# A change to a kernel

A Trainium2 kernel in raw Bass. Each change is traced through the code before it is run; then its result is given, and at the end why.

## The inputs

From the reference program:

~~~python
D_MODEL = 2048
BATCH = 1
SEQ = 256
DEPTH = 1
CHUNK = 64
Q_BLOCK = 128
ROPE_THETA = 500000.0
ROPE_FRACTION = 4
NORM_EPS = 1e-6
ATTN_HEAD_DIM = 128
ATTN_WIDTH = D_MODEL // 2
ATTN_HEADS = ATTN_WIDTH // ATTN_HEAD_DIM
ATTN_KV_HEADS = max(1, ATTN_HEADS // 4)
KV_WIDTH = ATTN_KV_HEADS * ATTN_HEAD_DIM
IDX_HEADS = 8
IDX_HEAD_DIM = 64
TOPK_MAX = 256
RWKV_HEAD_DIM = 64
RWKV_WIDTH = D_MODEL - ATTN_WIDTH
RWKV_HEADS = RWKV_WIDTH // RWKV_HEAD_DIM
DECAY_LORA = 64
ICLR_LORA = 64
GATE_LORA = 64
GN_EPS = 64e-5
MIX_WIDTH = ATTN_WIDTH + RWKV_WIDTH
D_FF = 5632
PROJ_SPLITS = (ATTN_WIDTH, KV_WIDTH, KV_WIDTH,
               IDX_HEADS * IDX_HEAD_DIM, IDX_HEAD_DIM, IDX_HEADS,
               RWKV_WIDTH, RWKV_WIDTH, RWKV_WIDTH,
               DECAY_LORA, ICLR_LORA, GATE_LORA)
PROJ_WIDTH = sum(PROJ_SPLITS)
kernel_name = 'hymba_dsa_rwkv7_macaron_block'
~~~

The reference program's inputs, by name, type and shape:

~~~text
x: float32 [1, 256, 2048]
ffn1_norm: float32 [1, 2048]
ffn1_w_gate: float32 [1, 2048, 5632]
ffn1_w_up: float32 [1, 2048, 5632]
ffn1_w_down: float32 [1, 5632, 2048]
mix_norm: float32 [1, 2048]
w_in: float32 [1, 2048, 5384]
w_out: float32 [1, 2048, 2048]
rwkv_mu_r: float32 [1, 1024]
rwkv_mu_k: float32 [1, 1024]
rwkv_mu_v: float32 [1, 1024]
rwkv_mu_w: float32 [1, 64]
rwkv_mu_a: float32 [1, 64]
rwkv_mu_g: float32 [1, 64]
rwkv_w0: float32 [1, 1024]
rwkv_w2: float32 [1, 64, 1024]
rwkv_a0: float32 [1, 1024]
rwkv_a2: float32 [1, 64, 1024]
rwkv_g2: float32 [1, 64, 1024]
rwkv_k_k: float32 [1, 1024]
rwkv_k_a: float32 [1, 1024]
rwkv_r_k: float32 [1, 16, 64]
rwkv_gn_gain: float32 [1, 1024]
rwkv_gn_bias: float32 [1, 1024]
ffn2_norm: float32 [1, 2048]
ffn2_w_gate: float32 [1, 2048, 5632]
ffn2_w_up: float32 [1, 2048, 5632]
ffn2_w_down: float32 [1, 5632, 2048]
final_norm: float32 [2048]
~~~

## The kernel

This version passes the check below. Parts that the changes do not touch are left out, as marked.

~~~python
from contextlib import ExitStack
import numpy as np
import concourse.bass as bass
from concourse import mybir
F32 = mybir.dt.float32
F32R = mybir.dt.float32r
ALU = mybir.AluOpType
ACT = mybir.ActivationFunctionType
AX = mybir.AxisListType
P = 128
D = 2048
S = 256
TB = S // P
F = 5632
COLS = 512
KD = D // P
# ... lines 17 to 19 left out
RW = 1024
NT = RW // P
SLOTS = 4
KT = 2
GD = KD // KT
GF = KF // KT
FC = F // COLS
DC = D // COLS
MIX_GROUPS = 11 * GD + DC * GD
AH = 8
KVW = 256
ATT_SCALE = float(P) ** -0.5
IDX_HEADS = 8
IDX_SCALE = (IDX_HEADS ** -0.5) * (64 ** -0.5)
TOPK = 64
TAKEN = -float(2.0 ** 127)
HIDDEN = -float(2.0 ** 126)
OFF = -1e30
RH = 16
C = 64
NCHUNK = S // C
# ... lines 41 to 69 left out
def build(nc, a, out):
    with ExitStack() as ctx:
# ... lines 72 to 81 left out
        raw = sb("raw", [P, SLOTS, KT, COLS])
        whi = sb("whi", [P, SLOTS, KT, COLS], F32R)
        wlo = sb("wlo", [P, SLOTS, KT, COLS], F32R)
        xh = sb("xh", [P, KD, S], F32R)
        xl = sb("xl", [P, KD, S], F32R)
        consts = sb("consts", [P, CONST_WIDTH])
        ident = consts[:, 0:128]
# ... lines 89 to 100 left out
        stage = sb("stage", [P, 2, TB, COLS])
        silu, act = stage[:, 0], stage[:, 1]
        fgain = stage[:, :, :, :].rearrange("p a b c -> p (a b c)")
        UNIT = NT * S * 4
        arena = sb("arena", [P, 11 * UNIT // 4])
        def at(name, shape, where, unit=0, plus=0, dt=F32):
            return nc.alloc_sbuf_tensor_at(name, shape, dt, offset=address[where.name] + unit * UNIT + plus)
        KB = 1024
        xs = at("xs", [P, TB, D], arena)
        hh = at("hh", [P, KF, S], arena, dt=F32R)
        hl = at("hl", [P, KF, S], arena, plus=KF * S * 4, dt=F32R)
        ar = at("ar", [P, 2, NT, S], arena, 0)
        kk, r = ar[:, 0, :, :], ar[:, 1, :, :]
        k, v = at("k", [P, NT, S], arena, 2), at("v", [P, NT, S], arena, 3)
        temp = at("temp", [P, 5, S], arena, 7)
        qk = at("qk", [P, 10, S], arena, plus=61 * KB)
        vals = at("vals", [P, TB, S], arena, plus=71 * KB)
        qi = at("qi", [P, 5, S], arena, plus=73 * KB)
        lora = at("lora", [P, 2, S], arena, plus=78 * KB)
# ... lines 120 to 131 stand in the diff
        lsum = at("lsum", [P, NT, S], arena, 5)
        pinv = at("pinv", [P, NT, S], arena, 5)
        bonus = at("bonus", [P, NT, S], arena, 5)
        iclr = at("iclr", [P, NT, S], arena, 6)
        gate = at("gate", [P, NT, S], xh, 1)
        hstat = at("hstat", [P, 3, S], stage, plus=4 * KB)
        ka1 = sb("ka1", [P, NT])
        pend = sb("pend", [P, NT * NCHUNK, 1])
        a_tok = at("a_tok", [P, TB, RW], arena, 3)
        v_tok = at("v_tok", [P, TB, RW], arena, 4)
        b_tok = at("b_tok", [P, TB, RW], arena, 0)
        k_tok = at("k_tok", [P, TB, RW], arena, 6)
        bx = at("bx", [P, 2 * RH, 2, C], whi)
        kx = at("kx", [P, 2 * RH, 2, C], wlo)
# ... lines 146 to 162 stand in the diff
        psB = pb("psB", [P, TB, COLS])
        psT = pb("psT", [P, 2 * COLS])
        psM = pb("psM", [P, 2 * COLS])
        pA, pB = (ps[:, :, :].rearrange("p b c -> p (b c)") for ps in (psA, psB))
        pT, pM = psT[:, :], psM[:, :]
        PER = 2 * GD
        m0 = FC * PER + DC * GF
        raw_landed = [sem(f"raw_landed{i}") for i in range(SLOTS)]
        hi_ready = sem("hi_ready")
# ... lines 172 to 196 left out
        round_full = sem("round_full")
# ... lines 198 to 204 left out
        def load_group(sp, src, base, n, per, j, ncol=COLS):
            g = base + j
            slot = g % SLOTS
            if not (isinstance(n, int) and g + n * per < SLOTS):
                sp.wait_ge(hi_ready, n * per + g - SLOTS + 1)
                sp.wait_ge(lo_ready, n * per + g - SLOTS + 1)
            sp.dma_start(raw[:, slot, :, 0:ncol], src).then_inc(raw_landed[slot], 16)
        def split_hi(base, n, per, j, ncol=COLS):
# ... lines 213 to 218 left out
            nc.scalar.copy(whi[:, slot, :, 0:ncol], raw[:, slot, :, 0:ncol]).then_inc(hi_ready, 1)
        def split_lo(base, n, per, j, ncol=COLS):
# ... lines 221 to 225 left out
            nc.vector.tensor_tensor(wlo[:, slot, :, 0:ncol], raw[:, slot, :, 0:ncol],
                                    whi[:, slot, :, 0:ncol].bitcast(F32), ALU.subtract).then_inc(lo_ready, 1)
        def wait_group(base, n, per, j):
            nc.tensor.wait_ge(lo_ready, n * per + base + j + 1)
        def project_tokens(ps, h, l, base, n, per, j, k0, first, last, ncol=COLS):
            wait_group(base, n, per, j)
            slot = (base + j) % SLOTS
            for t in range(KT):
                for tb in range(TB):
                    tok = slice(tb * P, tb * P + P)
# ... lines 236 to 242 left out
        def norm_act(f):
            if f == 0:
                nc.scalar.wait_ge(x_landed, 16)
            else:
                nc.scalar.wait_ge(x_added, DC * f)
            nc.scalar.activation(xs[:, 0, :], x[:, 0, :], ACT.Square, accum_out=ss[:, 0:1]).then_inc(square_ready, 1)
            nc.scalar.wait_ge(norm_step, 2 * f + 1)
            nc.scalar.activation(ss[:, 4:6], ss[:, 2:4], ACT.Sqrt).then_inc(root_ready, 1)
        def norm_dve(f):
            if f == 0:
                nc.vector.wait_ge(x_landed, 16)
            else:
                nc.vector.wait_ge(x_added, DC * f)
# ... lines 256 to 261 left out
            nc.vector.reciprocal(ss[:, 6:8], ss[:, 4:6]).then_inc(norm_step, 1)
# ... lines 263 to 267 left out
        def turn_norm(f):
            for q in range(KD // QK):
                nc.tensor.wait_ge(xs_ready, TB * (f + 1))
# ... lines 271 to 290 left out
        def norm_lo(f):
            for q in range(KD // QK):
                nc.vector.wait_ge(xh_ready, (KD // QK) * f + q + 1)
                ps = (psT, psM)[q % 2]
                for t in range(QK):
                    k = q * QK + t
                    g = f * KD + k
                    mm = nc.vector.scalar_tensor_tensor(xl[:, k, :], ps[:, t * S:t * S + S], pcol[:, g:g + 1],
# ... lines 299 to 434 left out
        def mix_load(sp):
            for j in range(GD):
                g = m0 + j
                slot = g % SLOTS
                sp.wait_ge(hi_ready, g - SLOTS + 1)
                sp.wait_ge(lo_ready, g - SLOTS + 1)
# ... lines 441 to 444 left out
            sp.wait_ge(x_added, DC)
            sp.dma_start(lora_w[0:64, :], a["rwkv_w2"]).then_inc(lora_landed, 16)
            sp.dma_start(lora_w[64:P, :], a["rwkv_a2"]).then_inc(lora_landed, 16)
            sp.dma_start(lora_g[0:64, :], a["rwkv_g2"]).then_inc(lora_landed, 16)
# ... lines 449 to 451 left out
        def out_load(sp, g0, g1):
            for g in range(g0, g1):
                c, j = g // GD, g % GD
                load_group(sp, rows(a["w_out"], j * KT)[:, :, c * COLS:(c + 1) * COLS], w0_out, 0, 0, g)
# ... lines 456 to 464 left out
        def project_small_tokens(ps, at, step, col, width, base, j, k0, first, last):
            slot = (base + j) % SLOTS
            for t in range(KT):
                for tb in range(TB):
                    tok = slice(tb * P, tb * P + P)
# ... lines 470 to 502 left out
        def tiles(ps):
            return ps[:, :].rearrange("p (t s) -> p t s", s=S)
        def in_out(c):
            nc.scalar.wait_ge(group_used, m0 + (c + 1) * GD)
            ps = (pA, pB)[c % 2]
            if c == 0:
# ... lines 509 to 511 left out
                last = nc.scalar.activation(widx[:, :, :], pA[:, 2 * S:2 * S + TB * IDX_HEADS]
                                            .rearrange("p (b h) -> p b h", b=TB), ACT.Copy, scale=IDX_SCALE)
            elif c < 7:
                half = 4 * ((c - 1) % 2)
                if c == 5:
                    full(nc.scalar, "bonus", 1)
                last = nc.scalar.copy((k, r, v)[(c - 1) // 2][:, half:half + 4, :], tiles(ps))
            elif c == 7:
                nc.scalar.copy(qk[:, 8:10, :], tiles(pB)[:, 0:2, :])
                last = nc.scalar.copy(vals[:, :, :], tiles(pB)[:, 2:4, :])
            elif c == 8:
                last = nc.scalar.copy(qi[:, 0:4, :], tiles(ps))
            else:
                last = nc.scalar.copy(qk[:, 4 * (c - 9):4 * (c - 8), :], tiles(ps))
            last.then_inc(in_read, 1)
# ... lines 527 to 544 stand in the diff
            if before[name, i]:
                nc.tensor.wait_ge(round_read[pair[name, i]], before[name, i])
            return PAIRS[pair[name, i]]
        def filled(mm):
            mm.then_inc(round_full, 1)
        def full(eng, name, i):
            eng.wait_ge(round_full, number[name, i] + 1)
            return PAIRS[pair[name, i]]
        def read(ins, name, i):
            ins.then_inc(round_read[pair[name, i]], 1)
        def stored(eng, name, i):
            eng.wait_ge(round_read[pair[name, i]], before[name, i] + 1)
        steps = {name: sem("done_" + name) for name in (
            "qi_roped", "q_roped", "score0_7", "max0", "max1", "exp0", "exp1", "prob0", "prob1",
            "att_hi0", "att_hi1", "lora_wa", "lora_g", "tanh", "gsig", "v1", "kk_sq", "kk_root", "kk_inv",
# ... lines 560 to 562 left out
        vector_step = sem("vector_step")
# ... lines 564 to 570 left out
        def need(eng, name):
            eng.wait_ge(steps[name], 1)
# ... lines 573 to 577 left out
        V, A, T = nc.vector, nc.scalar, nc.tensor
        def tt(out, a0, a1, op):
            return V.tensor_tensor(out, a0, a1, op)
        def vdone(ins, name):
            done(ins, name)
            after(name)
        def vread(ins, name, i):
            read(ins, name, i)
            stored(nc.vector, name, i)
        def adone(ins, name):
            done(ins, name)
            nc.scalar.wait_ge(steps[name], 1)
        def aread(ins, name, i):
            read(ins, name, i)
            stored(nc.scalar, name, i)
        def head_rows(h):
            return slice(64 * (h % 2), 64 * (h % 2) + 64)
        def rope(arr, swap_buf, cosv, sinv, rows_, nt, mask, tag):
            vdone(V.stream_shuffle(swap_buf, arr, mask), tag + "_swapped")
            cb = cosv.unsqueeze(1).to_broadcast([rows_, nt, S])
            sb_ = sinv.unsqueeze(1).to_broadcast([rows_, nt, S])
# ... lines 599 to 662 stand in the diff
            for i in range(2):
                ps = fill("idx", 2 * tb + i)
                for m in range(4):
                    h = 4 * i + m
                    at = (2 * (h % 2) + (h % 4) // 2) * S
# ... lines 668 to 701 stand in the diff
        def cols(name):
            c = 3 * KD + NT * _CHANNELS.index("rwkv_" + name)
            return pcol[:, c:c + NT]
        def chunks(arr):
            return arr[:, :, :].rearrange("p t (c s) -> p (t c) s", s=C)
        def lerp(arr, t0, n, tag, mus, rows_=P):
            part = arr[0:rows_, t0:t0 + n, :]
            diff = temp[0:rows_, 0:n, :]
            tt(diff[:, :, 1:S], part[:, :, 0:S - 1], part[:, :, 1:S], ALU.subtract)
            vdone(V.tensor_scalar(diff[:, :, 0:1], part[:, :, 0:1], -1.0, None, ALU.mult), tag + "_d")
            for t in range(n):
                last = V.scalar_tensor_tensor(part[:, t, :], diff[:, t, :], mus(t0 + t), part[:, t, :],
                                              ALU.mult, ALU.add)
            vdone(last, tag)
        def win_dve():
# ... lines 717 to 729 left out
            for t in range(NT):
                last = V.tensor_tensor_scan(lsum[:, t, :], keep, sw[:, t, :], 0.0, ALU.mult, ALU.add)
# ... lines 732 to 736 left out
            for t in range(NT):
                last = V.tensor_scalar(kk[:, t, :], k[:, t, :], col("k_k", t), None, ALU.mult)
# ... lines 739 to 751 left out
            for t in range(NT):
                last = V.tensor_scalar(ksq[:, t, :], iclr[:, t, :], col("k_a", t), ka1[:, t:t + 1],
# ... lines 754 to 763 left out
            for t in range(NT):
                last = V.scalar_tensor_tensor(ksq[:, t, :], r[:, t, :], col("r_k", t), k[:, t, :],
# ... lines 766 to 776 left out
            tt(a_dec[:, :, 1:C], a_dec[:, :, 1:C], chunks(pdec)[:, :, 0:C - 1], ALU.mult).then_inc(a_rest, 1)
# ... lines 778 to 805 left out
        def rope_heads(arr, swap_buf, tag):
            rope(arr, swap_buf, cos_q, sin_q, 32, arr.shape[1], [16 + i for i in range(16)] + list(range(16)), tag)
        def win_act():
# ... lines 809 to 813 left out
            def sigmoids(name, dst, bias, i):
                ps = full(A, name, i)
                for t in range(4):
                    last = A.activation(dst[:, 4 * i + t, :], tiles(ps)[:, t, :], ACT.Sigmoid,
                                        bias=col(bias, 4 * i + t))
# ... lines 819 to 844 left out
            for i in range(2):
                copy_tokens("at", a_tok, i)
            splits(78, NCH * GD)
            in_out(NCH - 1)
        def copy_tokens(name, dst, i):
            ps = full(A, name, i)
            aread(A.copy(dst[:, i, :], ps[:, :]), name, i)
        def rwkv_systems():
            for name, dst in (("bx", bx), ("kx", kx)):
                for i in range(4):
                    ps = full(V, name, i)
                    vread(tt(dst[:, 8 * i:8 * i + 8, :, :].rearrange("p j a t -> p j (a t)"),
                            ps[:, :].rearrange("p (j a) -> p j a", j=8),
                            mask2.unsqueeze(1).to_broadcast([P, 8, 2 * C]), ALU.mult), name, i)
# ... lines 859 to 871 stand in the diff
            for q in range(31):
                if q:
                    V.wait_ge(substituted, q)
                shape = [P, 31 - q, q + 1]
                tmp = subst[:, 0:(31 - q) * (q + 1)].rearrange("p (t s) -> p t s", s=q + 1)
                tt(tmp, nv[:, q, q + 1:32].unsqueeze(2).to_broadcast(shape),
                   tv[:, q, 0:q + 1].unsqueeze(1).to_broadcast(shape), ALU.mult).then_inc(multiplied, 1)
# ... lines 879 to 897 stand in the diff
                half, blk = c % 2, c // 2
                hp = slice(64 * half, 64 * half + 64)
                if c:
                    ps = full(V, "sa", c)
# ... lines 902 to 907 stand in the diff
                        vdone(tt(sdec[:, :, :], state[:, :, :], pend[:, c:32:4, :].to_broadcast([P, NT, C]),
                                ALU.mult), f"sdec{c}")
                    ps = full(V, "st", c)
                    s3 = ps[:, 0:COLS].rearrange("p (t v) -> p t v", v=C)
                    if c:
                        step = tt(state[:, :, :], sdec[:, :, :], s3, ALU.add)
                    else:
                        step = V.tensor_copy(state[:, :, :], s3)
                    vread(step, "st", c)
                if c:
                    need(V, f"y_intra{c}")
# ... lines 919 to 924 stand in the diff
                vread(V.scalar_tensor_tensor(yi, tiles(ps), -1.0 / C, yi, ALU.mult, ALU.add), "mean", i)
# ... lines 926 to 931 stand in the diff
            vdone(V.reciprocal(hstat[0:RH, 2, :], hstat[0:RH, 1, :]), "gn_inv")
            for i in range(2):
                ps = full(V, "vb", i)
                vread(tt(y[:, 4 * i:4 * i + 4, :], y[:, 4 * i:4 * i + 4, :], tiles(ps), ALU.mult), "vb", i)
            for i in range(2):
                stored(V, "vb", i)
            for t in range(NT):
                last = V.tensor_scalar(y[:, t, :], y[:, t, :], col("gn_gain", t), col("gn_bias", t),
                                       ALU.mult, ALU.add)
            vdone(last, "y_affine")
            for i in range(2):
                stored(V, "bonus", i)
            vdone(tt(y[:, :, :], y[:, :, :], bonus[:, :, :], ALU.add), "y_bonus")
            for i in range(2):
                stored(V, "g", i)
            vdone(tt(y[:, :, :], y[:, :, :], gate[:, :, :], ALU.mult), "y_gated")
            need(V, "mix_hi")
            vdone(tt(xl[:, NT:2 * NT, :], y[:, :, :], xh[:, NT:2 * NT, :].bitcast(F32), ALU.subtract), "mix_lo")
# ... lines 950 to 969 stand in the diff
                              ps[:, COLS:2 * COLS].rearrange("p (t s) -> p t s", s=C))
                if c:
# ... lines 972 to 977 stand in the diff
            adone(A.copy(xh[:, NT:2 * NT, :], y[:, :, :]), "mix_hi")
        def channel_rounds(name, lhs, rhs, width=S):
            for i in range(2):
                ps = fill(name, i)
                for t in range(4):
                    mm = T.matmul(ps[:, t * S:(t + 1) * S], lhs(4 * i + t), rhs, start=True, stop=True)
                filled(mm)
        def spread(name):
            for i in range(2):
                ps = fill(name, i)
                for t in range(4):
                    mm = T.matmul(ps[:, t * S:(t + 1) * S], to_channels[0:RH, 4 * i + t, :], hstat[0:RH, 2, :],
                                  start=True, stop=True)
                filled(mm)
        def head_sums(name, src):
# ... lines 993 to 1033 left out
        def systems_pe():
            T.wait_ge(in_read, NCH)
            for name, arr in (("bx", iclr), ("kx", k)):
                for i in range(4):
                    blk, par = i // 2, i % 2
                    hs = slice(64 * par, 64 * par + 64)
                    ps = fill(name, i)
                    for t in range(NT):
                        for half in range(2):
                            c = 2 * blk + half
                            mm = T.matmul(ps[64 * half:64 * half + 64, t * 2 * C:(t + 1) * 2 * C].rearrange(
                                              "p (a s) -> p a s", a=2),
                                          arr[hs, t, c * C:(c + 1) * C],
                                          ar[hs, :, t, c * C:(c + 1) * C],
# ... lines 1048 to 1058 stand in the diff
                stored(T, "vt", i)
            for i in range(4):
                stored(T, "kx", i)
            def by_chunk(name, lhs, rhs, extra=None):
                for blk in range(2):
                    ps = fill(name, blk)
                    for jj in range(RH):
                        for half in range(2):
                            hs = slice(64 * half, 64 * half + 64)
                            mm = T.matmul(ps[hs, jj * C:(jj + 1) * C], lhs(hs, blk, jj), rhs(hs, blk, jj),
                                          start=True, stop=True)
                    filled(mm)
            def hcol(jj):
                h = 2 * (jj % NT) + jj // NT
                return slice(h * C, h * C + C)
# ... lines 1074 to 1090 left out
            for i in range(2):
                stored(T, "m2", i)
                stored(T, "akv", i)
                stored(T, "at", i)
            by_chunk("sa0", lambda hs, b, jj: tt_all[hs, b * RH + jj, :], lambda hs, b, jj: akv[hs, b, jj * C:(jj + 1) * C])
            for blk in range(2):
                ps = fill("gt", blk)
                for half in range(2):
                    hs = slice(64 * half, 64 * half + 64)
                    for jj in range(RH):
                        par, t = jj // NT, jj % NT
                        mm = T.matmul(ps[64 * par:64 * par + 64, half * COLS + t * C:half * COLS + (t + 1) * C],
                                      a_tok[hs, blk, hcol(jj)], tt_all[hs, blk * RH + jj, :], start=True, stop=True)
                filled(mm)
            for i in range(2):
                stored(T, "gt", i)
# ... lines 1107 to 1112 stand in the diff
                if c:
                    stored(T, "st", c - 1)
                    ps = fill("sa", c)
                    for jj in range(RH):
                        par, t = jj // NT, jj % NT
                        ch = slice(64 * par, 64 * par + 64)
                        mm = T.matmul(ps[hs, jj * C:(jj + 1) * C],
                                      gt[ch, blk, half * COLS + t * C:half * COLS + (t + 1) * C], state[ch, t, :],
                                      start=True, stop=True)
                    filled(mm)
                ps = fill("ys", c)
                if c:
                    for jj in range(RH):
# ... lines 1126 to 1132 left out
                for jj in range(RH):
                    par, t = jj // NT, jj % NT
                    ch = slice(64 * par, 64 * par + 64)
                    out_ = ps[ch, COLS + t * C:COLS + (t + 1) * C]
                    j = blk * RH + jj
                    T.matmul(out_, sa[hs, jj * C:(jj + 1) * C], bx[hs, j, 1, :], start=True, stop=False)
                    mm = T.matmul(out_, v_tok[hs, blk, hcol(jj)], kx[hs, j, 1, :], start=False, stop=True)
                filled(mm)
                if c < NCHUNK - 1:
                    ps = fill("st", c)
                    for jj in range(RH):
                        par, t = jj // NT, jj % NT
                        ch = slice(64 * par, 64 * par + 64)
                        out_ = ps[ch, t * C:(t + 1) * C]
# ... lines 1147 to 1155 stand in the diff
            spread("vb")
        def mix_sp_dmas(eng):
            for i in range(4):
                stored(eng, "bx", i)
            for q in range(4):
                half = q % 2
                eng.dma_start(n_dram[q].rearrange("j s t -> s j t"),
# ... lines 1163 to 1170 stand in the diff
            eng.dma_start(t_dram[1].rearrange("q j s t -> (q j) (s t)"), tinv[:, :]).then_inc(inv_stored, 16)
            eng.wait_ge(inv_stored, 32)
            for q in range(4):
                half = q % 2
                eng.dma_start(tt_all[32 * q:32 * q + 32, :, 32 * half:32 * half + 32],
                              t_dram[0, q].rearrange("j s t -> s j t")).then_inc(inv_landed, 16)
                if half == 0:
                    eng.dma_start(t_plain[32 * q:32 * q + 32, :, :],
                                  t_dram[1, q].rearrange("j t s -> t j s")).then_inc(inv_landed, 16)
        def out_pe():
            need(T, "mix_lo")
            for i in range(TB):
                stored(T, "pv", i)
            for c in range(DC):
                if c >= 2:
                    T.wait_ge(x_added, DC + c - 1)
# ... lines 1187 to 1189 left out
        def out_act():
            for g in range(DC * GD):
                split_hi(w0_out, 0, 0, g)
        def out_dve():
            def add(c):
                V.wait_ge(group_used, w0_out + (c + 1) * GD)
                xc = x[:, :, c * COLS:(c + 1) * COLS]
                tt(xc, (psA, psB)[c % 2][:, :, :], xc, ALU.add).then_inc(x_added, 1)
            for g in range(DC * GD):
                split_lo(w0_out, 0, 0, g)
                if g > GD and g % GD == SLOTS - 1:
                    add(g // GD - 1)
            add(DC - 1)
# ... lines 1203 to 1209 stand in the diff
            norm_act(1)
# ... lines 1211 to 1217 stand in the diff
            for j in range(SLOTS):
                split_lo(m0, 0, 0, j, SMALL)
            norm_dve(1)
# ... lines 1221 to 1234 stand in the diff
        ffn1, ffn2 = a["ffn1"], a["ffn2"]
        base2 = FFN_GROUPS + MIX_GROUPS
        block = ctx.enter_context(nc.Block())
        @block.sync
        def _(sp):
            xv = a["x"].rearrange("(b p) d -> p b d", p=P)
            sp.dma_start(x[:, :, :], xv).then_inc(x_landed, 16)
            sp.dma_start(consts[:, :], a["consts"]).then_inc(const_landed, 16)
            n = 0
            for name in ("ffn1_norm", "mix_norm", "ffn2_norm"):
                sp.dma_start(prow[n:n + KD, :], a[name].rearrange("(k p) -> k p", p=P)).then_inc(const_landed, 16)
                n += KD
            for name in _CHANNELS:
                sp.dma_start(prow[n:n + NT, :], a[name].rearrange("(k p) -> k p", p=P)).then_inc(const_landed, 16)
# ... lines 1249 to 1255 left out
            sp.wait_ge(x_added, (3) * DC)
            sp.dma_start(fgain[:, :], a["final_norm"].rearrange("(o d) -> o d", o=1).to_broadcast([P, D]))\
                .then_inc(gain_landed, 16)
            sp.wait_ge(out_ready, TB)
            sp.dma_start(out.rearrange("(b p) d -> p b d", p=P), xs[:, :, :]).then_inc(out_stored, 16)
            sp.wait_ge(out_stored, 16)
        @block.scalar
        def _(act_engine):
# ... lines 1264 to 1276 left out
        def _(dve):
# ... lines 1278 to 1293 left out
            dve.wait_ge(xs_ready, TB * (4))
# ... lines 1295 to 1297 left out
        def _(pe):
            pe.wait_ge(const_landed, 16 * (8 + len(_CHANNELS)))
            nc.tensor.transpose(psM[:, 0:P], prow[:, :], ident)
            nc.tensor.transpose(psM[:, P:P + 2], prow2[:, :], ident[0:2, 0:2]).then_inc(params_turned, 1)
# ... lines 1302 to 1332 left out
~~~

## The check

Each version is built for the chip and then run in the instruction-level simulator with its race detector on. The run must end, and the outputs must be finite and agree with the reference within bounds. A version can fail by a data race, a semaphore race, a deadlock, NaN or inf, wrong values, a read of memory that it has not written, or a refusal by the build. The simulator fills memory that was never written with NaN and refuses most reads of bytes that still belong to an earlier tile. The race detector takes semaphore waits and drains, with what follows from them, as order. Queue order serves between TensorE's matmuls and transposes, except in the row-tile case below; on another engine it does not order a compute instruction's write after an earlier compute instruction's read, whatever the distance. It also counts as data races, when nothing orders them, two engines on one PSUM bank and 32-partition quadrant, reads included; two matmuls from different row tiles of one tiling mode into one bank and quadrant; and two Pool instructions in which different Q7 cores both read or both write the same 16 partitions, the cores being counted from each operand's start partition. A wait on an engine's compute instruction covers its earlier compute instructions. Most reads of SBUF or PSUM bytes last written under another tensor's name are refused, padding included.

## Change 1, to the kernel above

~~~diff
--- before.py
+++ after.py
@@ -120,12 +120,13 @@
         lora_w = at("lora_w", [P, RW], arena, plus=80 * KB)
         lora_g = at("lora_g", [P, RW], arena, plus=84 * KB)
         widx = sb("widx", [P, TB, IDX_HEADS])
-        att = at("att", [P, AH, S], raw, 0)
-        relu = at("relu", [P, IDX_HEADS, S], raw, 1)
+        att = (at("att0", [P, AH, P], raw, 1, 4 * KB), at("att1", [P, AH, S], raw, 0))
+        turned = at("turned", [P, AH, S], raw, 0)
+        relu = (at("relu0", [P, IDX_HEADS, P], stage, 0), at("relu1", [P, IDX_HEADS, S], raw, 0))
         prob_t = at("prob_t", [P, TB, AH, P], xl, 1)
         score = at("score", [P, TB, S], arena, 7)
         top8 = at("top8", [P, 8], arena, 7, 2 * KB)
-        top = at("top", [P, 3 * AH], arena, 7, 2 * KB + 64)
+        top = [at(f"top{i}", [P, 3 * AH], arena, 7, 2 * KB + 64 + 96 * i) for i in range(TB)]
         ksq = at("ksq", [P, NT, S], arena, 3)
         sw = at("sw", [P, NT, S], arena, 4)
         pdec = at("pdec", [P, NT, S], arena, 4)
@@ -146,17 +147,17 @@
         tt_all = at("tt_all", [P, 2 * RH, C], arena, 2)
         nsys = at("nsys", [P, 1024], arena, 10)
         tinv = at("tinv", [P, 1024], arena, 10, 4 * KB)
-        subst = at("subst", [P, 1024], arena, 8)
-        t_plain = at("t_plain", [P, 2 * RH, 32], arena, 8, 4 * KB)
-        xm = at("xm", [P, 2 * RH, 32], arena, 9)
-        sa = at("sa", [P, RW], arena, 9, 4 * KB)
-        akv = at("akv", [P, TB, RW], arena, 7)
-        sa0 = at("sa0", [P, TB, RW], xl, 1)
-        gt = at("gt", [P, TB, RW], stage)
+        subst = at("subst", [P, 1024], stage, 0, 4 * KB)
+        t_plain = at("t_plain", [P, 2 * RH, 32], raw, 1)
+        xm = at("xm", [P, 2 * RH, 32], arena, 9, KB)
+        akv = at("akv", [P, TB, RW], xl, 1)
+        sa0 = at("sa0", [P, TB, RW], stage)
+        gt = at("gt", [P, TB, RW], arena, 3)
         state = at("state", [P, NT, C], arena, 10)
         sdec = at("sdec", [P, NT, C], arena, 10, 2 * KB)
-        y = at("y", [P, NT, S], arena, 7)
-        ysq = at("ysq", [P, NT, S], arena, 8)
+        sa = at("sa", [P, RW], arena, 10, 4 * KB)
+        y = at("y", [P, NT, S], arena, 2)
+        ysq = at("ysq", [P, NT, S], arena, 3)
         n_dram = nc.dram_tensor("n_dram", [4, 2 * RH, 32, 32], F32, kind="Internal").ap()
         t_dram = nc.dram_tensor("t_dram", [2, 4, 2 * RH, 32, 32], F32, kind="Internal").ap()
         psA = pb("psA", [P, TB, COLS])
@@ -527,18 +528,18 @@
         PAIRS = (pA, pB, pT, pM)
         early = [("z", 0), ("z", 1), ("za", 0), ("za", 1), ("kn", 0), ("kb", 0), ("kb", 1), ("bonus", 0), ("bonus", 1),
                  ("vt", 0), ("vt", 1), ("at", 0), ("at", 1)]
-        names = [("bx", i) for i in range(4)] + [("kx", i) for i in range(4)]
-        names += [("idx", 0), ("idx", 1), ("bt", 0), ("bt", 1), ("kt", 0), ("kt", 1), ("g", 0), ("g", 1),
-                  ("idx", 2), ("idx", 3), ("qk", 0), ("pt", 0), ("pv", 0),
-                  ("qk", 1), ("qk", 2), ("pt", 1), ("pt", 2), ("pv", 1)]
-        names += [("akv", 0), ("akv", 1), ("m1", 0), ("m1", 1), ("m2", 0), ("m2", 1), ("sa0", 0), ("sa0", 1),
-                  ("gt", 0), ("gt", 1)]
-        for c in range(NCHUNK):
-            names += [("sa", c)] * (c > 0) + [("ys", c)] + [("st", c)] * (c < NCHUNK - 1)
-        names += [("mean", 0), ("mean", 1), ("var", 0), ("vb", 0), ("vb", 1)]
-        number = {name: n for n, name in enumerate(early + names)}
+        by_turns = [("bx", i) for i in range(4)] + [("kx", i) for i in range(4)]
+        by_turns += [("idx", 0), ("idx", 1), ("g", 0), ("g", 1), ("bt", 0), ("bt", 1), ("kt", 0), ("kt", 1),
+                     ("idx", 2), ("idx", 3), ("akv", 0), ("akv", 1), ("m1", 0), ("m1", 1), ("m2", 0), ("m2", 1),
+                     ("sa0", 0), ("sa0", 1), ("gt", 0), ("gt", 1)]
+        late = [("qk", 0, 0), ("qk", 1, 1), ("ys", 0, 2), ("st", 0, 3), ("qk", 2, 0),
+                ("sa", 1, 2), ("ys", 1, 3), ("st", 1, 2), ("pt", 0, 1), ("sa", 2, 3), ("ys", 2, 2), ("st", 2, 3),
+                ("pv", 0, 0), ("sa", 3, 2), ("ys", 3, 3), ("pt", 1, 1), ("pt", 2, 0),
+                ("mean", 0, 2), ("mean", 1, 3), ("pv", 1, 1), ("var", 0, 2), ("vb", 0, 0), ("vb", 1, 3)]
+        number = {name: n for n, name in enumerate(early + by_turns + [(name, i) for name, i, _ in late])}
         pair = {name: 2 + n % 2 for n, name in enumerate(early)}
-        pair.update({name: n % 4 for n, name in enumerate(names)})
+        pair.update({name: n % 4 for n, name in enumerate(by_turns)})
+        pair.update({(name, i): p for name, i, p in late})
         before = {name: sum(pair[other] == pair[name] and number[other] < number[name] for other in number)
                   for name in number}
         def fill(name, i):
@@ -599,64 +600,69 @@
             vdone(tt(swap_buf, swap_buf, sb_, ALU.mult), tag + "_sin")
             vdone(tt(arr, arr, cb, ALU.mult), tag + "_cos")
             vdone(tt(arr, arr, swap_buf, ALU.add), tag + "_roped")
-        def attention_dve():
-            for tb in range(TB):
-                nk = (tb + 1) * P
-                sc = score[:, tb, 0:nk]
-                for i in range(2):
-                    stored(V, "idx", 2 * tb + i)
-                for h in range(IDX_HEADS):
-                    src = relu[:, 4 * (h // 4) + 2 * (h % 2) + (h % 4) // 2, 0:nk]
-                    if h == 0:
-                        step = V.tensor_scalar(sc, src, widx[:, tb, 0:1], None, ALU.mult)
-                    else:
-                        step = V.scalar_tensor_tensor(sc, src, widx[:, tb, h:h + 1], sc, ALU.mult, ALU.add)
-                    vdone(step, f"score{tb}_{h}")
-                vdone(V.memset(score[0:64, tb, nk - 64:nk], HIDDEN), f"hidden{tb}")
-                for i in range(TOPK // 8):
-                    vdone(V.max(top8[:, :], sc), f"top{tb}_{i}")
-                    vdone(V.match_replace(sc, top8[:, :], sc, TAKEN), f"taken{tb}_{i}")
-                vdone(V.tensor_scalar(sc, sc, TAKEN, OFF, ALU.not_equal, ALU.mult), f"bias{tb}")
-                for i in range(1 + tb):
-                    hs = AH // (1 + tb)
-                    ps = full(V, "qk", tb + i)
-                    vread(V.scalar_tensor_tensor(att[:, i * hs:(i + 1) * hs, 0:nk],
-                                                ps[:, 0:hs * nk].rearrange("p (h k) -> p h k", k=nk), ATT_SCALE,
-                                                sc.unsqueeze(1).to_broadcast([P, hs, nk]), ALU.mult, ALU.add),
-                         "qk", tb + i)
-                vdone(V.tensor_reduce(top[:, 0:AH], att[:, :, 0:nk], AX.X, ALU.max, negate=True), f"max{tb}")
-                need(V, f"exp{tb}")
-                vdone(V.reciprocal(top[:, 2 * AH:3 * AH], top[:, AH:2 * AH]), f"recip{tb}")
-                vdone(tt(att[:, :, 0:nk], att[:, :, 0:nk],
-                        top[:, 2 * AH:3 * AH].unsqueeze(2).to_broadcast([P, AH, nk]), ALU.mult), f"prob{tb}")
-                need(V, f"att_hi{tb}")
-                ps = PAIRS[pair["pv", tb]]
-                vread(tt(xl[:, 0:AH, tb * P:tb * P + P], ps[:, :].rearrange("p (h q) -> p h q", q=P),
-                        xh[:, 0:AH, tb * P:tb * P + P].bitcast(F32), ALU.subtract), "pv", tb)
+        def scores_dve(tb):
+            nk = (tb + 1) * P
+            sc = score[:, tb, 0:nk]
+            for i in range(2):
+                stored(V, "idx", 2 * tb + i)
+            for h in range(IDX_HEADS):
+                src = relu[tb][:, 4 * (h // 4) + 2 * (h % 2) + (h % 4) // 2, 0:nk]
+                if h == 0:
+                    step = V.tensor_scalar(sc, src, widx[:, tb, 0:1], None, ALU.mult)
+                else:
+                    step = V.scalar_tensor_tensor(sc, src, widx[:, tb, h:h + 1], sc, ALU.mult, ALU.add)
+                vdone(step, f"score{tb}_{h}")
+            vdone(V.memset(score[0:64, tb, nk - 64:nk], HIDDEN), f"hidden{tb}")
+            for i in range(TOPK // 8):
+                vdone(V.max(top8[:, :], sc), f"top{tb}_{i}")
+                vdone(V.match_replace(sc, top8[:, :], sc, TAKEN), f"taken{tb}_{i}")
+            vdone(V.tensor_scalar(sc, sc, TAKEN, OFF, ALU.not_equal, ALU.mult), f"bias{tb}")
+        def logits_dve(tb):
+            nk = (tb + 1) * P
+            hs = AH // (1 + tb)
+            for i in range(1 + tb):
+                ps = full(V, "qk", tb + i)
+                vread(V.scalar_tensor_tensor(att[tb][:, i * hs:(i + 1) * hs, 0:nk],
+                                             ps[:, 0:hs * nk].rearrange("p (h k) -> p h k", k=nk), ATT_SCALE,
+                                             score[:, tb, 0:nk].unsqueeze(1).to_broadcast([P, hs, nk]),
+                                             ALU.mult, ALU.add), "qk", tb + i)
+            vdone(V.tensor_reduce(top[tb][:, 0:AH], att[tb][:, :, 0:nk], AX.X, ALU.max, negate=True), f"max{tb}")
+        def probabilities_dve(tb):
+            nk = (tb + 1) * P
+            need(V, f"exp{tb}")
+            vdone(V.reciprocal(top[tb][:, 2 * AH:3 * AH], top[tb][:, AH:2 * AH]), f"recip{tb}")
+            vdone(tt(att[tb][:, :, 0:nk], att[tb][:, :, 0:nk],
+                     top[tb][:, 2 * AH:3 * AH].unsqueeze(2).to_broadcast([P, AH, nk]), ALU.mult), f"prob{tb}")
+        def attended_lo(tb):
+            need(V, f"att_hi{tb}")
+            ps = PAIRS[pair["pv", tb]]
+            vread(tt(xl[:, 0:AH, tb * P:tb * P + P], ps[:, :].rearrange("p (h q) -> p h q", q=P),
+                     xh[:, 0:AH, tb * P:tb * P + P].bitcast(F32), ALU.subtract), "pv", tb)
         def index_act(tb):
             nk = (tb + 1) * P
             for i in range(2):
                 ps = full(A, "idx", 2 * tb + i)
                 if tb:
-                    need(A, f"score{tb - 1}_{IDX_HEADS - 1}")
-                aread(A.activation(relu[:, 4 * i:4 * i + 4, 0:nk], tiles(ps)[:, :, 0:nk], ACT.Relu),
+                    need(A, "q_roped")
+                aread(A.activation(relu[tb][:, 4 * i:4 * i + 4, 0:nk], tiles(ps)[:, :, 0:nk], ACT.Relu),
                       "idx", 2 * tb + i)
-        def attention_act():
-            for tb in range(TB):
-                nk = (tb + 1) * P
-                need(A, f"max{tb}")
-                for h in range(AH):
-                    last = A.activation(att[:, h, 0:nk], att[:, h, 0:nk], ACT.Exp, bias=top[:, h:h + 1],
-                                        accum_out=top[:, AH + h:AH + h + 1])
-                adone(last, f"exp{tb}")
-                for i in range(1 + tb):
-                    ps = full(A, "pt", tb + i)
-                    if tb and i == 0:
-                        stored(A, "pv", 0)
-                    aread(A.copy(prob_t[:, i, :, :], ps[:, :].rearrange("p (h q) -> p h q", q=P)), "pt", tb + i)
-                ps = full(A, "pv", tb)
-                adone(A.copy(xh[:, 0:AH, tb * P:tb * P + P], ps[:, :].rearrange("p (h q) -> p h q", q=P)),
-                     f"att_hi{tb}")
+        def exponentials_act(tb):
+            nk = (tb + 1) * P
+            need(A, f"max{tb}")
+            for h in range(AH):
+                last = A.activation(att[tb][:, h, 0:nk], att[tb][:, h, 0:nk], ACT.Exp, bias=top[tb][:, h:h + 1],
+                                    accum_out=top[tb][:, AH + h:AH + h + 1])
+            adone(last, f"exp{tb}")
+        def turned_probabilities_act(tb):
+            for i in range(1 + tb):
+                ps = full(A, "pt", tb + i)
+                if tb and i == 0:
+                    full(A, "pv", 0)
+                aread(A.copy(prob_t[:, i, :, :], ps[:, :].rearrange("p (h q) -> p h q", q=P)), "pt", tb + i)
+        def attended_hi(tb):
+            ps = full(A, "pv", tb)
+            adone(A.copy(xh[:, 0:AH, tb * P:tb * P + P], ps[:, :].rearrange("p (h q) -> p h q", q=P)),
+                  f"att_hi{tb}")
         def index_pe(tb):
             nk = (tb + 1) * P
             tok = slice(tb * P, tb * P + P)
@@ -668,34 +674,32 @@
                     mm = T.matmul(ps[:, at:at + nk], qi[head_rows(h), h // 2, tok], qi[head_rows(h), 4, 0:nk],
                                   start=True, stop=True)
                 filled(mm)
-        def attention_pe():
-            need(T, "q_roped")
-            for tb in range(TB):
-                nk = (tb + 1) * P
-                tok = slice(tb * P, tb * P + P)
-                hs = AH // (1 + tb)
+        def logits_pe(tb, i):
+            nk = (tb + 1) * P
+            hs = AH // (1 + tb)
+            ps = fill("qk", tb + i)
+            for m in range(hs):
+                h = i * hs + m
+                mm = T.matmul(ps[:, m * nk:(m + 1) * nk], qk[:, h, tb * P:tb * P + P], qk[:, 8 + h // 4, 0:nk],
+                              start=True, stop=True)
+            filled(mm)
+        def turn_probabilities_pe(tb):
+            need(T, f"prob{tb}")
+            for i in range(1 + tb):
+                ps = fill("pt", tb + i)
+                for h in range(AH):
+                    mm = T.transpose(ps[:, h * P:(h + 1) * P], att[tb][:, h, i * P:(i + 1) * P], ident)
+                filled(mm)
+        def attend_pe(tb):
+            ps = fill("pv", tb)
+            for i in range(1 + tb):
+                stored(T, "pt", tb + i)
+            for gr in range(2):
                 for i in range(1 + tb):
-                    ps = fill("qk", tb + i)
-                    for k in range(hs):
-                        h = i * hs + k
-                        mm = T.matmul(ps[:, k * nk:(k + 1) * nk], qk[:, h, tok], qk[:, 8 + h // 4, 0:nk],
-                                      start=True, stop=True)
-                    filled(mm)
-                need(T, f"prob{tb}")
-                for i in range(1 + tb):
-                    ps = fill("pt", tb + i)
-                    for h in range(AH):
-                        mm = T.transpose(ps[:, h * P:(h + 1) * P], att[:, h, i * P:(i + 1) * P], ident)
-                    filled(mm)
-                ps = fill("pv", tb)
-                for i in range(1 + tb):
-                    stored(T, "pt", tb + i)
-                for gr in range(2):
-                    for i in range(1 + tb):
-                        mm = T.matmul(ps[:, gr * COLS:(gr + 1) * COLS], vals[:, i, gr * P:(gr + 1) * P],
-                                      prob_t[:, i, 4 * gr:4 * gr + 4, :].rearrange("p h q -> p (h q)"),
-                                      start=(i == 0), stop=(i == tb))
-                filled(mm)
+                    mm = T.matmul(ps[:, gr * COLS:(gr + 1) * COLS], vals[:, i, gr * P:(gr + 1) * P],
+                                  prob_t[:, i, 4 * gr:4 * gr + 4, :].rearrange("p h q -> p (h q)"),
+                                  start=(i == 0), stop=(i == tb))
+            filled(mm)
         def col(name, t):
             c = 3 * KD + NT * _CHANNELS.index("rwkv_" + name) + t
             return pcol[:, c:c + 1]
@@ -859,13 +863,11 @@
             pe_ = pend[:, :, :].to_broadcast([P, NT * NCHUNK, C])
             vdone(tt(chunks(iclr), chunks(iclr), pe_, ALU.mult), "b_end")
             vdone(tt(chunks(k), chunks(k), pe_, ALU.mult), "k_end")
-            rope_heads(qk[0:32, 0:8, :], att[0:32, :, :], "q")
+            rope_heads(qk[0:32, 0:8, :], turned[0:32, :, :], "q")
         def rwkv_dve():
             stored(V, "g", 1)
             vdone(V.memset(tinv[:, :], 0.0), "t_zero")
             vdone(V.memset(tinv[:, 0:1024:33], 1.0), "t_one")
-            stored(V, "kt", 1)
-            vdone(V.memset(tt_all[:, :, :], 0.0), "tt_zero")
             V.wait_ge(sys_landed, 16)
             tv = tinv[:, :].rearrange("p (t s) -> p t s", s=32)
             nv = nsys[:, :].rearrange("p (s t) -> p s t", t=32)
@@ -879,19 +881,12 @@
                 V.wait_ge(multiplied, q + 1)
                 tt(tv[:, q + 1:32, 0:q + 1], tv[:, q + 1:32, 0:q + 1], tmp, ALU.add).then_inc(substituted, 1)
             V.wait_ge(substituted, 31)
+            stored(V, "kt", 1)
+            vdone(V.memset(tt_all[:, :, :], 0.0), "tt_zero")
             vdone(V.tensor_copy(subst[:, :].rearrange("p (s t) -> p s t", t=32),
                                tv.rearrange("p t s -> p s t")), "t_turned")
-            for i in range(2):
-                ps = full(V, "m1", i)
-                vread(V.tensor_copy(xm[64 * i + 32:64 * i + 64, :, :],
-                                   ps[64 * i + 32:64 * i + 64, :].rearrange("p (j s) -> p j s", s=32)), "m1", i)
-            for i in range(2):
-                ps = full(V, "m2", i)
-                vread(V.tensor_copy(tt_all[64 * i:64 * i + 32, :, 32:64],
-                                   ps[64 * i:64 * i + 32, :].rearrange("p (j s) -> p j s", s=32)), "m2", i)
-            for i in range(2):
-                ps = full(V, "sa0", i)
-                vread(V.tensor_copy(sa0[:, i, :], ps[:, :]), "sa0", i)
+            scores_dve(0)
+            scores_dve(1)
             for i in range(2):
                 stored(V, "sa0", i)
             for c in range(NCHUNK):
@@ -902,6 +897,7 @@
                     vread(tt(sa[hp, :], sa0[hp, blk, :], ps[hp, :], ALU.add), "sa", c)
                 else:
                     vdone(V.tensor_copy(sa[hp, :], sa0[hp, 0, :]), "sa_first")
+                    logits_dve(0)
                 if c < NCHUNK - 1:
                     if c:
                         stored(V, "st", c - 1)
@@ -919,6 +915,14 @@
                     ps = PAIRS[pair["ys", c]]
                     yc = y[:, :, c * C:(c + 1) * C]
                     vread(tt(yc, yc, ps[:, 0:COLS].rearrange("p (t s) -> p t s", s=C), ALU.add), "ys", c)
+                if c == 0:
+                    logits_dve(1)
+                elif c == 1:
+                    probabilities_dve(0)
+                elif c == 2:
+                    probabilities_dve(1)
+                else:
+                    attended_lo(0)
             for i in range(2):
                 ps = full(V, "mean", i)
                 yi = y[:, 4 * i:4 * i + 4, :]
@@ -926,6 +930,7 @@
             for i in range(2):
                 stored(V, "mean", i)
             vdone(tt(ysq[:, :, :], y[:, :, :], y[:, :, :], ALU.mult), "y_sq")
+            attended_lo(1)
             ps = full(V, "var", 0)
             vread(V.tensor_scalar(hstat[0:RH, 0, :], ps[0:RH, 0:S], 1.0 / C, GN_EPS, ALU.mult, ALU.add), "var", 0)
             need(V, "gn_root")
@@ -950,20 +955,27 @@
         def systems_act():
             index_act(0)
             for i in range(2):
-                copy_tokens("bt", b_tok, i)
-            for i in range(2):
-                copy_tokens("kt", k_tok, i)
-            for i in range(2):
                 ps = full(A, "g", i)
                 aread(A.copy(gate[:, 4 * i:4 * i + 4, :], tiles(ps)), "g", i)
+            for name, dst in (("bt", b_tok), ("kt", k_tok)):
+                for i in range(2):
+                    copy_tokens(name, dst, i)
             index_act(1)
+            for i in range(2):
+                copy_tokens("akv", akv, i)
         def rwkv_act():
             for i in range(2):
-                ps = full(A, "akv", i)
-                aread(A.copy(akv[:, i, :], ps[:, :]), "akv", i)
-            for i in range(2):
-                ps = full(A, "gt", i)
-                aread(A.copy(gt[:, i, :], ps[:, :]), "gt", i)
+                ps = full(A, "m1", i)
+                rows_ = slice(64 * i + 32, 64 * i + 64)
+                aread(A.copy(xm[rows_, :, :], ps[rows_, :].rearrange("p (j s) -> p j s", s=32)), "m1", i)
+            for i in range(2):
+                ps = full(A, "m2", i)
+                rows_ = slice(64 * i, 64 * i + 32)
+                aread(A.copy(tt_all[rows_, :, 32:64], ps[rows_, :].rearrange("p (j s) -> p j s", s=32)), "m2", i)
+            need(A, "score0_7")
+            for name, dst in (("sa0", sa0), ("gt", gt)):
+                for i in range(2):
+                    copy_tokens(name, dst, i)
             for c in range(NCHUNK):
                 ps = full(A, "ys", c)
                 step = A.copy(y[:, :, c * C:(c + 1) * C],
@@ -972,6 +984,16 @@
                     adone(step, f"y_intra{c}")
                 else:
                     aread(step, "ys", 0)
+                if c == 0:
+                    exponentials_act(0)
+                elif c == 1:
+                    turned_probabilities_act(0)
+                elif c == 2:
+                    exponentials_act(1)
+                    attended_hi(0)
+                else:
+                    turned_probabilities_act(1)
+                    attended_hi(1)
             stored(A, "var", 0)
             adone(A.activation(hstat[0:RH, 1, :], hstat[0:RH, 0, :], ACT.Sqrt), "gn_root")
             need(A, "y_gated")
@@ -1048,11 +1070,11 @@
                                           start=True, stop=True)
                     filled(mm)
             index_pe(0)
+            channel_rounds("g", lambda t: lora_g[0:64, t * P:(t + 1) * P], lora[0:64, 1, :])
             need(T, "b_end")
             turn_tokens("bt", lambda t, i: iclr[:, t, i * P:(i + 1) * P])
             need(T, "k_end")
             turn_tokens("kt", lambda t, i: k[:, t, i * P:(i + 1) * P])
-            channel_rounds("g", lambda t: lora_g[0:64, t * P:(t + 1) * P], lora[0:64, 1, :])
             index_pe(1)
         def rwkv_pe():
             for i in range(2):
@@ -1107,6 +1129,9 @@
                 stored(T, "bt", i)
                 stored(T, "kt", i)
                 stored(T, "sa0", i)
+            need(T, "q_roped")
+            logits_pe(0, 0)
+            logits_pe(1, 0)
             for c in range(NCHUNK):
                 half, blk = c % 2, c // 2
                 hs = slice(64 * half, 64 * half + 64)
@@ -1147,9 +1172,18 @@
                         T.matmul(out_, b_tok[hs, blk, hcol(jj)], sa[hs, jj * C:(jj + 1) * C], start=True, stop=False)
                         mm = T.matmul(out_, k_tok[hs, blk, hcol(jj)], v_tok[hs, blk, hcol(jj)], start=False, stop=True)
                     filled(mm)
+                if c == 0:
+                    logits_pe(1, 1)
+                elif c == 1:
+                    turn_probabilities_pe(0)
+                elif c == 2:
+                    attend_pe(0)
+                else:
+                    turn_probabilities_pe(1)
             for c in range(NCHUNK):
                 stored(T, "ys", c)
             within_heads("mean", y)
+            attend_pe(1)
             need(T, "y_sq")
             head_sums("var", ysq)
             need(T, "gn_inv")
@@ -1163,8 +1197,6 @@
                               bx[32 * q:32 * q + 32, :, 0, 32 * half:32 * half + 32]).then_inc(sys_stored, 16)
             eng.wait_ge(sys_stored, 64)
             eng.dma_start(nsys[:, :], n_dram.rearrange("q j s t -> (q j) (s t)")).then_inc(sys_landed, 16)
-            full(eng, "pt", 2)
-            out_load(eng, 0, SLOTS)
             need(eng, "t_turned")
             need(eng, "tt_zero")
             eng.dma_start(t_dram[0].rearrange("q j s t -> (q j) (s t)"), subst[:, :]).then_inc(inv_stored, 16)
@@ -1203,7 +1235,8 @@
         def mix_load_all(sp):
             mix_load(sp)
             mix_sp_dmas(sp)
-            out_load(sp, SLOTS, DC * GD)
+            full(sp, "pt", 2)
+            out_load(sp, 0, DC * GD)
         def mix_act():
             for j in range(SLOTS):
                 split_hi(m0, 0, 0, j, SMALL)
@@ -1211,7 +1244,6 @@
             norm_hi(1)
             win_act()
             systems_act()
-            attention_act()
             rwkv_act()
             out_act()
         def mix_dve():
@@ -1221,14 +1253,12 @@
             norm_lo(1)
             win_dve()
             rwkv_systems()
-            attention_dve()
             rwkv_dve()
             out_dve()
         def mix_pe():
             turn_norm(1)
             win_pe()
             systems_pe()
-            attention_pe()
             rwkv_pe()
             out_pe()
         added_before_down = [0, 2 * DC]
~~~

### Trace

1. The hunks in order.
 - Buffers: `att` and `relu` become pairs, `turned` and `top[i]` appear, and `subst`, `t_plain`, `xm`, `akv`, `sa0`, `gt`, `sa`, `y`, `ysq` move.
 - Round tables: `by_turns` (number modulo 4) and `late` (explicit pairs).
 - The attention functions are split per engine and per `tb`. The rope of q uses `turned`.
 - `rwkv_dve`: `tt_zero` moves below the substitution, and scores, logits, probabilities and `attended_lo` are interleaved.
 - `systems_act` and `rwkv_act`: g goes earlier, and m1, m2 and sa0 copies move to the scalar engine.
 - `systems_pe` and `rwkv_pe`: same interleaving.
 - SP: the early `out_load` is dropped and the whole load follows `full(sp, "pt", 2)`.

2. Byte map. UNIT is 8*256*4 = 8 KB.
 - raw (16 KB): `att1`, `turned` and `relu1` at 0–8, `t_plain` at 8–12, `att0` at 12–16.
 - stage (8 KB): `relu0` 0–4, `subst` 4–8, `sa0` 0–8, `hstat` 4–7.
 - arena: `tt_all` and `y` 16–24; `a_tok`, `gt` and `ysq` 24–32; score 56–58; `top8` at 58; `top0` and `top1` at 58 KB + 64 and + 160, 96 bytes each; qk 61–71; vals 71–73; `xm` 73–77 inside qi's 73–78; state, `sdec` and `sa` 80–88 over nsys and tinv.
 - `akv` and `prob_t` share the upper half of xl. Nothing grows.

3. Does the numbering follow PE's issue order? PE after the systems: idx0, idx1, g, bt, kt, idx2, idx3, akv, m1, m2, sa0, gt (the akv to m2 fills are left out), as `by_turns`. Then qk0, qk1; c=0: ys0, st0, qk2; c=1: sa1, ys1, st1, pt0; c=2: sa2, ys2, st2, pv0; c=3: sa3, ys3, pt1, pt2; then mean0, mean1, pv1, var, vb0, vb1. This equals `late` entry by entry, so `round_full` counts name the right rounds.

4. Can a fill wait for a read that comes later?
 - qk2 (pair 0) needs qk0 read: V does `logits_dve(0)` before it waits for st0.
 - sa1 (pair 2) needs ys0, read by A ahead of `exponentials_act(0)`. ys1 (3) needs st0; st1 (2) needs sa1.
 - pt0 (1) needs qk1 read and `prob0`. V reaches prob0 after ys1 and `exp0`; A's exp0 needs only `max0`, from V at c=0.
 - sa2 (3) needs ys1; ys2 (2) st1; st2 (3) sa2. pv0 (0) needs qk2, read by V at the end of c=0.
 - sa3 (2) needs ys2; ys3 (3) st2. pt1 needs `prob1`, which V makes after ys2 and `exp1`; A runs exp1 before it waits for pv0.
 - pt2 (0) needs pv0 read, which is V's `attended_lo(0)` at c=3. That needs `att_hi0`, done by A in c=2, and y_intra3, which A does before `turned_probabilities_act(1)`. No cycle.
 - pv1 (1) needs pt1 read and is issued before PE's `need(T, "y_sq")`. V waits for `att_hi1` after y_sq, so both advance.

5. Do the read counts stay one per round? ys 0 is counted by A's `aread`; later ys by V's `vread` after `y_intra`. pv is counted only by V in `attended_lo`, after A's `adone`. Each fill waits for every earlier read of its pair, so increments of one pair are serialised although A and V both make them. A and V also never meet on one bank: those two rounds are ordered by `need`.

6. Systems phase. V's `stored(V, "g", 1)` needs A past idx0, idx1 and g; PE fills those before `need(T, "b_end")`. A's `index_act(1)` waits for `q_roped`, which V issues at the end of `rwkv_systems`, before that wait. PE's idx2 is pair 0 after bt0. Closed.
 Does g now run before its inputs? `systems_pe` begins with `T.wait_ge(in_read, NCH)`. Where lora_g's arrival and `gsig` are awaited is left out; the sigmoid is an A instruction of `win_act`, whose final `in_out` gives the last `in_read`.

7. `relu1` over `turned`: A writes raw 0–8 only after `need(A, "q_roped")`, the rope's last read. `att1` goes there after V's own scores, each `vdone`. `relu0` in stage 0–4 is read by scores 0; A's sa0 copy into stage waits with `need(A, "score0_7")`. Other users of stage 0–4 in the window are in left-out lines.

8. `subst` under `sa0`: the DMA to `t_dram[0]` reads subst; SP waits `inv_stored` 32 before it issues the `inv_landed` loads. sa0's matmuls read the landed tt_all; PE's wait for it is in left-out lines, and A copies after `full`. The same chain frees tinv before V writes `sa`, since V waits `stored(V, "sa0", i)`. `hstat` overlays sa0 only after V's last sa add; `vread` waits for it.

9. `tt_zero` later: k (16–24) has been read, by `stored(V, "kt", 1)`. SP still does `need(eng, "tt_zero")` before loading into tt_all. A's m2 copy comes after PE's m2 round and touches columns 32:64 only, apart from the loaded blocks. A copying `xm` into qi's bytes: m1 full follows idx3 in PE order, so qi's matmuls are complete. The 1 KB shift keeps xm above vals.

10. `gt` over `a_tok`: gt 0 covers 24–28 KB and is written while PE may run gt 1. Round gt 0 reads `a_tok[hs, 0]`, the same 4 KB; round gt 1 reads `a_tok[hs, 1]`, 28–32 KB. Disjoint, so that suspicion falls away. `y` over tt_all starts after ys0 is full, past every tt_all matmul. `ysq` over gt is written after the means, past sa3.

11. `prob_t` over `akv`: sa0's matmuls precede pt0. For tb=1, `prob_t[:, 0]` is rewritten only after `full(A, "pv", 0)`, meaning the attend of block 0 is complete; PE matmuls complete in program order, as the Trainium skill's TensorE page says. Both slots are written before pv1, with `stored(T, "pt", 1 + i)`.

12. Values and first reads. att0 is wholly written (hs = 8, nk = 128); att1 by two rounds of 4 heads of 256 keys. max, exp, reciprocal and product use `top[tb]`, so block 1's max may precede block 0's reciprocal without harm. The accumulators land in columns 8:16 and V waits `exp{tb}`. Score block 1 is computed before the loop and nothing else printed writes 56–59 KB.

13. SP's `out_load(sp, 0, DC * GD)` overwrites raw after pt2 is full. Both att arrays have then been transposed, and t_plain's matmuls are far earlier. Its group waits are unchanged, and `out_act` splits into whi only after A's `mix_hi`. A's new copies from PSUM at partitions 32 and 96 are of 32 rows, and PSUM is readable by the scalar engine.

14. Weighing: no fault stands. The riskiest new access is `gt` written over a_tok while PE still runs, closed by the block index in `a_tok[hs, blk, hcol(jj)]`; next is sa0 over relu0, closed by `need(A, "score0_7")`. Residual doubt lies in left-out users of stage and raw within the window. The forecast is that the version passes.

Verdict before the run: it passes the check (chance of passing: 83 in 100).

### Result

The version passed the check.

## Why change 1 passed

A near version failed with a data race:

~~~text
RaceCondition: Single-core race (core 0)
WRITE(sa0_94) without proper synchronization with prior op READ(relu0_65) which is DVE instruction #603, but this WRITE is only synchronized with DVE instructions through #602.
Prior Instruction I-4436 : DVE TensorScalarPtr wait:S[round_read1]>=3 out=[dt.float32@score_68_set:[[512, 128], [1, 128]]] in=[dt.float32@relu0_65_set:[[1024, 128], [1, 128]], dt.float32@widx_set:[[16, 128], [1, 1]]] op0=AluOpType.mult reverse0=False op1=AluOpType.bypass reverse1=False apply_transpose=False is_tensor_scalar_addr=False is_scalar_tensor_tensor=False is_tensor_tensor_scan=False negate_second_output=False  update:S[vector_step]++1
[cut]
~~~

From that version to this one:

~~~diff
--- before.py
+++ after.py
@@ -973,4 +973,5 @@
                 rows_ = slice(64 * i, 64 * i + 32)
                 aread(A.copy(tt_all[rows_, :, 32:64], ps[rows_, :].rearrange("p (j s) -> p j s", s=32)), "m2", i)
+            need(A, "score0_7")
             for name, dst in (("sa0", sa0), ("gt", gt)):
                 for i in range(2):
~~~

The easiest place to break is `stage`. `relu0` takes its first 4 KB and `sa0` all 8 KB. V reads `relu0` in `scores_dve(0)` while A copies the sa0 rounds into `sa0`.

The rule, from the task's check and the message, is that an engine's write needs a path of semaphore waits or drains from every earlier read of those bytes by another engine. `copy_tokens("sa0", sa0, i)` waits only for PE's filled round. Its chain back to V runs through `tt_all` and the SP loads, which wait for `t_turned` and `tt_zero`. V issues both before `scores_dve(0)`, so the chain covers no score. (PE's wait on the loads is in left-out lines.)

The near version shows this. The write to `sa0_94` is ordered with DVE only through #602, and the unordered read is #603. That read is the head-0 multiply on `relu0_65`. Its wait, `round_read1` >= 3, fits the third read of pair 1 (bx 1, kx 1, idx 1).

The version here differs by `need(A, "score0_7")` before the copies. That step is signalled by the last head of block 0, and a wait on an engine's compute instruction covers its earlier compute instructions, so all eight `relu0` reads precede the write. `relu1` lies in `raw`, so the block-1 scores need no such wait.

On a chip. No chip run of this version is shown, and a pass in the simulator leaves that open.

The trace in hindsight. The forecast was right. Step 7 decided it, by quoting `need(A, "score0_7")` as what separates `relu0` from `sa0`; step 14 ranked that pair second, behind `gt` over `a_tok`.

Step 12 is false in "nothing else printed writes 56–59 KB": `top8` and `top` write from 58 KB up, and `lerp` writes `temp`, which starts at 56 KB. They do no harm here: `top8` and `top` lie past score's 56–58 KB, and the pass shows no clash with `temp`.

Steps 3, 6, 7 and 8 leaned on left-out lines: the fills from akv to m2, the waits for `lora_g` and `gsig`, other users of `stage`, and PE's wait on `inv_landed`. The pass settles these for the simulator only.

To carry over. When a change overlays one engine's output on a buffer another engine still reads, check that the writer's semaphore chain reaches the last of those reads, and not merely an instruction that the reading engine issued before them.
